# A change to a kernel

A Trainium2 kernel in raw Bass. Each change is traced through the code before it is run; then its result is given, and at the end why.

## The inputs

From the reference program:

~~~python
D_MODEL = 1024
BATCH = 1
SEQ = 1024
DEPTH = 1
D_MIX = D_MODEL
SB_HEAD_DIM = 64
D_SB = D_MIX // 2
SB_HEADS = D_SB // SB_HEAD_DIM
BLOCK_Q = 128
D_LRU = D_MIX // 4
LRU_BLOCKS = 4
LRU_BLOCK = D_LRU // LRU_BLOCKS
LRU_CONV_WIDTH = 4
LRU_C = 8.0
D_CONF = D_MIX // 4
CONF_CONV_WIDTH = 31
D_IN = 3 * D_SB + 2 * D_LRU + 2 * D_CONF
N_GROUPS = 4
EXPERTS_PER_GROUP = 8
N_EXPERTS = N_GROUPS * EXPERTS_PER_GROUP
TOP_K_FINE = 2
D_EXPERT = D_MODEL // 2
MOE_BLOCK = 256
EPS = 1e-6
DEPTH_2 = 2
GRID_W = 64
CTX_LEN = 256
DEEPNORM_ALPHA = (2 * DEPTH_2) ** 0.25
DEEPNORM_BETA = (8 * DEPTH_2) ** -0.25
LN_EPS = 1e-6
N_EVEN = (DEPTH_2 + 1) // 2
N_ODD = DEPTH_2 // 2
GLA_HEADS = 4
GLA_DK = 64
GLA_DV = 128
GLA_QK_W = GLA_HEADS * GLA_DK
GLA_V_W = GLA_HEADS * GLA_DV
GLA_GATE_RANK = 16
GLA_TAU = 16.0
GLA_CHUNK = 64
MLA_HEADS = 8
MLA_NOPE = 64
MLA_ROPE = 32
MLA_V = 64
MLA_Q_RANK = 256
MLA_KV_RANK = 128
MLA_V_W = MLA_HEADS * MLA_V
MLA_SCALE = (MLA_NOPE + MLA_ROPE) ** -0.5
def setup_inputs(seed=0):
    out = dict(first_inputs(seed))
    for name, value in second_inputs(seed + 1).items():
        if name != "x":
            out[name + "_2"] = value
    return out
def setup_inputs(seed=0):
    import zlib
    import numpy as np
    out = dict(_drawn_inputs(seed))
    spreads = {}
    factors = {'k_norm_g': 2.785,
     'lru_ba': 8.0,
     'lru_bx': 6.201,
     'conf_ln_b': 4.255,
     'conf_pw_b': 2.903,
     'ctx_2': 8.0,
     'c_ctx_2': 4.153,
     'ada_b_2': 5.148,
     'gla_b_2': 8.0,
     'gla_norm_g_2': 8.0,
     'mla_q_norm_g_2': 8.0,
     'mla_w_uq_2': 6.905,
     'mla_kv_norm_g_2': 8.0,
     'sgu_b_2': 4.841}
    for name, (base, spread) in spreads.items():
        noise = np.random.default_rng([zlib.crc32(name.encode()), seed]).standard_normal(out[name].shape)
        drawn = base * np.exp(spread * noise) if base else spread * noise
        out[name] = jnp.asarray(drawn.astype(out[name].dtype))
    for name, factor in factors.items():
        out[name] = (out[name] * factor).astype(out[name].dtype)
    return out
~~~

## The kernel

This version passes the check below. Parts that the changes do not touch are left out, as marked.

~~~python
from contextlib import ExitStack
import concourse.bass as bass
from concourse import mybir
F32 = mybir.dt.float32
F32R = mybir.dt.float32r
I32 = mybir.dt.int32
U32 = mybir.dt.uint32
ALU = mybir.AluOpType
ACT = mybir.ActivationFunctionType
AX = mybir.AxisListType.X
ADD, SUB, MUL, MAX, MIN = ALU.add, ALU.subtract, ALU.mult, ALU.max, ALU.min
EPS = 1e-6
# ... lines 13 to 16 left out
    def up(self, *key):
        self.n += self.step
        assert not Signal.settled or self.count[key] == self.n, (self.sem, key)
        self.count[key] = self.n
        return self.sem, self.step
    def at(self, *key):
        return self.sem, self.count[key] if Signal.settled else self.count.get(key, 0)
# ... lines 24 to 26 left out
    def up(self, *key):
        return self.base.up(self.stage, *key)
    def at(self, *key):
        return self.base.at(self.stage, *key)
# ... lines 31 to 42 left out
    def wait_ge(self, sem, value):
        if value > self.had.get(id(sem), 0):
            self.had[id(sem)] = value
            self.e.wait_ge(sem, value)
# ... lines 47 to 51 left out
        self.banks, self.bank, self.before, self.empty = banks, {}, {}, {}
        self.start()
    def start(self):
        self.at, self.held = {}, {}
    def take(self, key, order):
        n = self.at.get(order, 0)
        self.at[order] = n + 1
# ... lines 59 to 61 left out
        self.before[key] = self.held.get(b)
# ... lines 63 to 118 left out
def build(nc, A, out):
    constants_at = {}
    at = 0
# ... lines 122 to 128 left out
    with ctx:
        MEM = ctx.enter_context(nc.sbuf_tensor("mem", [128, 401 * K4 // 2], F32))
# ... lines 131 to 142 left out
        def mem(kb, shape, p=128):
            n = 1
            for s in shape:
                n *= s
            o = round(kb * K4)
            ap = MEM[0:p, o:o + n]
            if len(shape) == 2:
                ap = ap.rearrange("p (a b) -> p a b", a=shape[0])
            if len(shape) == 3:
                ap = ap.rearrange("p (a b c) -> p a b c", a=shape[0], b=shape[1])
            return ap
# ... lines 154 to 199 left out
        class Pieces:
# ... lines 201 to 237 left out
            def split_scalar(self, p, i):
                kb, _, R, n = self.pieces[i]
                w = R // 2 * n
                p.wait_ge(*self.landed(i))
                for q in range(2):
                    h, _ = self.halves(kb, w, q)
                    p.e.activation(h, mem(kb + 8, [R * n])[:, w * q:w * q + w], ACT.Copy).then_inc(*self.hi_done.up(i, q))
# ... lines 245 to 278 left out
        class Turned:
# ... lines 280 to 352 left out
            def split_scalar(self, p, half=None, cs=range(8)):
                for q, c, m in self.blocks(half, cs):
                    s_ = slice(128 * self.g * q, 128 * self.g * q + 128 * m)
                    src, h = PB.ps(self.name, q, c)[:, 0:128 * m], self.dst.hi[c][:, s_]
                    p.wait_ge(*self.pe.at(q, c))
                    if self.shift is None:
                        o = p.e.activation(h, src, ACT.Copy, scale=self.scale[:, c:c + 1])
                    else:
                        if c % 2 and self.mods:
                            p.wait_ge(*self.dve.at("mod", q, c))
                        else:
                            p.then(p.e.activation(src, src, ACT.Identity, scale=self.scale[:, c:c + 1], bias=self.shift[:, c:c + 1]),
                                   self.act, "mod", q, c)
                        o = p.e.activation(h, src, ACT.Copy)
                    o.then_inc(*self.act.up("hi", q, c))
# ... lines 368 to 438 left out
        def norm1_scalar(p):
# ... lines 440 to 443 left out
            WI.split_scalar(p, 0)
            p.wait_ge(*g1_in.at())
            n1.split_scalar(p, 0)
            WI.split_scalar(p, 1)
# ... lines 448 to 535 left out
        def project_scalar(p, lru, conf):
            for k, (j, half) in enumerate(CU):
                if k == 1:
                    n1.split_scalar(p, 1)
# ... lines 540 to 544 left out
                if k >= 2:
                    WI.split_scalar(p, k)
                run(conf, 6 * (k == 3))
            for j in range(4):
# ... lines 549 to 556 left out
                if j == 2:
                    WI.split_scalar(p, 4)
            p.e.preload_act_table_set(LN_EXP)
            for k, (e, half) in enumerate(QKT):
# ... lines 561 to 569 left out
                if k in SPLIT_AT:
                    WI.split_scalar(p, SPLIT_AT[k])
# ... lines 572 to 1062 left out
            rsqrt(p, NR[3 * half + t], PB.ps("on", half, t), 128 * (j1 - j0), on_act, half, t).then_inc(*on_act.up("r", half, t))
# ... lines 1064 to 1071 left out
                                             ).then_inc(*on_dve.up("y", half, j))
            for t, (j0, j1) in enumerate(GROUPS):
                for j in range(j0, j1):
                    p.wait_ge(*on_act.at("hi", half, j))
                    p.e.tensor_tensor(YL[j][:, s0], yt(j)[:, s0], YH[j][:, s0].bitcast(F32), SUB).then_inc(*on_dve.up("lo", half, j))
        def w_out_tensor(p):
            out_norm_tensor(p, 0)
            p.wait_ge(*wo_dve.at(7))
            for i in range(NT):
                p.wait_ge(*on_dve.at("lo", i // 4, 3))
                for q in range(2):
                    ps = take(p, "wo", i, q)
                    for j in range(8):
                        last = mm3(p, ps[:, :], Y2, WO2_, j, slice(128 * i, 128 * i + 128), slice(512 * q, 512 * q + 512), j == 0, j == 7)
                    last.then_inc(*wo_pe.up(i, q))
                if i == 0:
                    out_norm_tensor(p, 1)
        def w_out_scalar(p):
            out_norm_scalar(p, 0)
            for j in range(6, 8):
                split_wo_scalar(p, j)
            out_norm_scalar(p, 1)
        def w_out_vector(p):
            out_norm_vector(p, 0)
            for j in range(4, 8):
                split_wo_vector(p, j)
            for i in range(NT):
                p.wait_ge(*x_in[i].at("again"))
                for q in range(2):
                    s_ = slice(512 * q, 512 * q + 512)
                    p.wait_ge(*wo_pe.at(i, q))
                    p.e.tensor_tensor(X[:, i, s_], PB.ps("wo", i, q), X[:, i, s_], ADD).then_inc(*wo_dve.up("x", i, q))
                    PB.frees(("wo", i, q), wo_dve.at("x", i, q))
                if i == 0:
                    out_norm_vector(p, 1)
                p.wait_ge(*wo_dve.at("x", i, 1))
                bn_row(p, n2_dve, i, X[:, i, :])
# ... lines 1109 to 1115 stand in the diff
        cond_in, bias_in, ada_out = load("cond_in"), load("ada_bias_in"), load("ada_out")
        ada_pe, ada_act, ada_pool_ = sig("ada_pe"), sig("ada_act"), sig("ada_pool")
        def ada_pool(p):
            p.e.dma_start(cnd[:, 0:8], A["c_2"][0].rearrange("(p c) -> p c", c=8)).then_inc(*cond_in.up("c"))
            p.e.dma_start(cnd[:, 8:16], A["c_ctx_2"].rearrange("(p c) -> p c", c=8)).then_inc(*cond_in.up("all"))
            p.wait_ge(*on_pe.at("sum", 1, 2))
            p.e.memset(SCP, 0.0).then_inc(*ada_pool_.up("zero"))
        def ada_silu(p):
            p.wait_ge(*cond_in.at("all"))
            p.wait_ge(*ada_pool_.at("zero"))
            p.e.activation(SCP[:, :, 0:2], cnd.rearrange("p (m c) -> p c m", m=2), ACT.Silu).then_inc(*ada_act.up("silu"))
        def ada_slot(i):
            return slot_in[{184.5: 104}.get(ADA_AT[i][0], ADA_AT[i][0])]
        def ada_fetch(p, i):
            g, k = i // 4, i % 4
            if i >= 5:
                p.wait_ge(*ada_pe.at(i - 5))
            if i == 5:
                p.wait_ge(*n2_pe.at("t", 0, 7))
                p.wait_ge(*h2_out.at(3))
            for h in range(2):
                dst, n0 = mem(ADA_AT[i][h], [2048]), 2048 * g
                for l, (a, b) in enumerate(((n0, min(n0 + 2048, 3072)), (max(n0, 3072), n0 + 2048))):
                    if a < b:
                        p.e.dma_start(dst[:, a - n0:b - n0],
                                      A["ada_w_2"][l].rearrange("(p c) n -> p c n", c=8)[:, 2 * k + h, a - 3072 * l:b - 3072 * l]
                                      ).then_inc(*ada_slot(i).up("ada", i, h, l))
        def ada_landed(i):
            return ada_slot(i).at("ada", i, 1, 0 if i < 4 else 1)
        def ada_sync(p):
# ... lines 1146 to 1151 stand in the diff
            for i in range(2, 12):
                ada_fetch(p, i)
        def ada_tensor(p, i0, i1):
            for i in range(i0, i1):
                g, k = i // 4, i % 4
                ps = take_bank(p, 5 + g, "ada", g) if k == 0 else PB.ps("ada", g)
                if k == 0:
                    p.wait_ge(*ada_act.at("silu"))
                    p.wait_ge(*bias_in.at())
                    for j in range(4):
                        n = 4 * g + j
                        mm(p, ps[32 * j:32 * j + 32, :], cst("ident")[0:12, n:n + 1].broadcast_to([12, 32]), BIA, True, False)
                p.wait_ge(*ada_landed(i))
                for h in range(2):
                    for j in range(4):
                        last = mm(p, ps[32 * j:32 * j + 32, :], SCP[:, 2 * k + h, :], mem(ADA_AT[i][h], [2048])[:, 512 * j:512 * j + 512],
                                  False, k == 3 and h == 1)
                last.then_inc(*ada_pe.up(i))
        def ada_rows(p, g):
            p.wait_ge(*ada_pe.at(4 * g + 3))
            p.then(p.e.activation(ARW[g], PB.ps("ada", g), ACT.Copy), ada_act, "rows", g)
            PB.frees(("ada", g), ada_act.at("rows", g))
            for j in range(4):
                n = 4 * g + j
                p.e.dma_start(ada_d[n // 6, :, 512 * (n % 6):512 * (n % 6) + 512], ARW[g][32 * j:32 * j + 2, :]).then_inc(*ada_out.up(n))
        h2d = nc.dram_tensor("h2d", [T, D], F32).ap()
        y2d = nc.dram_tensor("y2d", [2 * T, D], F32).ap()
        H2T = mem(128, [8, T])
        WR = mem(33, [8, 36])
        G2R = mem(196, [1024])
        H2 = [mem(kb, [D]) for kb in (112, 116, 120, 124, 96, 100, 104, 108)]
        LT = mem(60, [512])
        FEW = (0, 1, 2, 3, 4)
        wr_in, g2_in, h2_out, h2_rest_out = load("wr_in"), load("g2_in"), load("h2_out"), load("h2_rest_out")
        n2_pe, n2_act, n2_dve = sig("n2_pe"), sig("n2_act"), sig("n2_dve")
        def norm2_sync(p):
# ... lines 1188 to 1194 stand in the diff
            p.e.tensor_tensor(sq8, sq8, mvv[:, :, 1], ADD).then_inc(*n2_dve.up("ms"))
            p.wait_ge(*n2_act.at("rs"))
            p.wait_ge(*g2_in.at())
            for q in range(2):
                for j in range(4):
                    i = 4 * q + j
                    if i == 6:
                        p.wait_ge(*ada_pe.at(1))
                    p.e.scalar_tensor_tensor(H2[i], X[:, i, :], rs8[:, i:i + 1], G2R, MUL, MUL).then_inc(*n2_dve.up("h", i))
                for c in range(1, 8, 2):
                    p.wait_ge(*n2_pe.at("t", q, c))
                    p.e.tensor_copy(H2T[:, c, 512 * q:512 * q + 512], PB.ps("h2", q, c)).then_inc(*n2_dve.up("t", q, c))
                    PB.frees(("h2", q, c), n2_dve.at("t", q, c))
        def norm2_scalar(p):
            ada_silu(p)
            p.e.preload_act_table_set(LN_EXP)
            p.wait_ge(*n2_dve.at("ms"))
            rsqrt(p, rs8, sq8, 1, n2_act, "rs").then_inc(*n2_act.up("rs"))
            for q in range(2):
                for j in range(4):
                    i = 4 * q + j
                    p.wait_ge(*n2_dve.at("h", i))
                    p.e.dma_start(h2d[128 * i:128 * i + 128, :], H2[i]).then_inc(*(h2_rest_out if q else h2_out).up(i))
                for c in range(0, 8, 2):
                    p.wait_ge(*n2_pe.at("t", q, c))
                    p.e.activation(H2T[:, c, 512 * q:512 * q + 512], PB.ps("h2", q, c), ACT.Copy).then_inc(*n2_act.up("t", q, c))
                    PB.frees(("h2", q, c), n2_act.at("t", q, c))
            p.wait_ge(*n2_pe.at("logits"))
            p.e.activation(LT[0:36, :], PB.ps("logits")[0:36, :], ACT.Copy)
            p.e.activation(LT[64:100, :], PB.ps("logits")[64:100, :], ACT.Copy).then_inc(*n2_act.up("logits"))
            PB.frees(("logits",), n2_act.at("logits"))
        def norm2_tensor(p):
            ada_tensor(p, 0, 2)
            for q in range(2):
                for c in range(8):
                    ps = take(p, "h2", q, c, order=FEW)
                    for j in range(4):
# ... lines 1232 to 1238 stand in the diff
                for q in range(2):
                    p.wait_ge(*(n2_dve if c % 2 else n2_act).at("t", q, c))
                    last = mm(p, ps[64 * q:64 * q + 36, :], WR[:, c, :], H2T[:, c, 512 * q:512 * q + 512], c == 0, c == 7)
            last.then_inc(*n2_pe.up("logits"))
            p.wait_ge(*n2_act.at("logits"))
            for i in range(NT):
                q0 = 64 * (i // 4)
                ps = PB.ps("tokens", i // 4) if i % 4 else take(p, "tokens", i // 4, order=FEW)
# ... lines 1247 to 1253 stand in the diff
            for s in shape:
                n *= s
            ap = mem(rt_at[0], list(shape))
            rt_at[0] += n / 256
            return ap
        rt_pe, rt_act, rt_dve = sig("rt_pe"), sig("rt_act"), sig("rt_dve")
        L = tmp(8, 36)
        LC, LF = L[:, :, 0:4], L[:, :, 4:36]
        i4 = cst("iota")[:, 0:4].unsqueeze(1).broadcast_to([128, 8, 4])
        i32_ = cst("iota")[:, 0:32].unsqueeze(1).broadcast_to([128, 8, 32])
        x4, x1, x2 = tmp(8), tmp(8), tmp(8)
        mc, ec, oc, sc, wg_ = tmp(8), tmp(8, 4), tmp(8, 4), tmp(8), tmp(8)
        mask, pen, LM = tmp(8, 32), tmp(8, 32), tmp(8, 32)
        m1, m2, o1, o2 = tmp(8), tmp(8), tmp(8, 32), tmp(8, 32)
        G1, G2 = small(8), small(8)
        e2, s2 = tmp(8), tmp(8)
        OO, PR, TOT = tmp(8, 32), tmp(8, 32), tmp(32)
        NV, NVI, CN, ON, BO = tmp(32), tmp(32), tmp(32), tmp(32), tmp(32)
        PO, OV, PS_ = tmp(8, 32), tmp(8, 32), tmp(8, 2)
        EB, EF = tmp(15, 32), tmp(16)
        EI = small(16).bitcast(I32)
        SLOT, BLK, RH, SL = tmp(16), tmp(16), mem(56, [16, NBLK]), mem(34.5, [16, 128])
        ROW, TOK = tmp(NBLK), tmp(NBLK)
        TABS = small(2 * NBLK).bitcast(I32)
        TAB, TROW = TABS[:, 0:NBLK], TABS[:, NBLK:2 * NBLK]
        def onehot(p, o, i, v, n, iota, idx, *key):
            p.then(p.e.tensor_tensor(o, i, bcast(v, n), ALU.is_equal), rt_dve, "eq", *key)
            p.then(p.e.tensor_scalar(o, o, -64.0, 64.0, MUL, ADD), rt_dve, "far", *key)
            p.then(p.e.tensor_tensor(o, o, iota, ADD), rt_dve, "at", *key)
            p.then(p.e.tensor_reduce(idx, o, AX, MIN), rt_dve, "first", *key)
            p.then(p.e.tensor_tensor(o, iota, bcast(idx, n), ALU.is_equal), rt_dve, "hot", *key)
        def whole(p, o, i, n, *key):
            p.then(p.e.tensor_scalar(o, i, 1.0 / n, -0.5 * (n - 1) / n, MUL, ADD), rt_dve, "middle", *key)
            p.then(p.e.tensor_scalar(o, o, 12582912.0, None, ADD), rt_dve, "rounded", *key)
            p.then(p.e.tensor_scalar(o, o, 12582912.0, None, SUB), rt_dve, "whole", *key)
        def router_vector(p):
# ... lines 1290 to 1339 left out
            p.then(e.tensor_tensor(OV, OV, BO.unsqueeze(1).broadcast_to([128, 8, 32]), MUL), rt_dve, "moved")
            p.then(e.tensor_tensor(PO, PO, OV, ADD), rt_dve, "slot")
            p.then(e.tensor_tensor(PO, PO, cst("eidx").unsqueeze(1).broadcast_to([128, 8, 32]), ADD), rt_dve, "place")
            for k, o in enumerate((o1, o2)):
                p.then(e.tensor_tensor(OV, PO, o, MUL), rt_dve, "of", k)
                p.then(e.tensor_reduce(PS_[:, :, k], OV, AX, ADD), rt_dve, "pos", k)
            place_ = PS_.rearrange("p a b -> p (a b)")
            whole(p, BLK, place_, 128, "block")
            e.scalar_tensor_tensor(SLOT, BLK, -128.0, place_, MUL, ADD).then_inc(*rt_dve.up("slot in block"))
            p.then(e.tensor_tensor(RH, cst("iota")[:, 0:NBLK].unsqueeze(1).broadcast_to([128, 16, NBLK]),
                                   BLK.unsqueeze(2).broadcast_to([128, 16, NBLK]), ALU.is_equal), rt_dve, "in block")
            e.tensor_tensor(RH, RH, cst("row").unsqueeze(2).broadcast_to([128, 16, NBLK]), MUL).then_inc(*rt_dve.up("row in block"))
            p.wait_ge(*rt_dve.at("slot in block"))
            for i in range(4):
                s_ = slice(4 * i, 4 * i + 4)
                e.tensor_tensor(SL[:, s_, :], cst("iota").unsqueeze(1).broadcast_to([128, 4, 128]),
                                SLOT[:, s_].unsqueeze(2).broadcast_to([128, 4, 128]), ALU.is_equal).then_inc(*rt_dve.up("in slot", i))
            io15 = cst("iota")[:, 0:15].unsqueeze(2).broadcast_to([128, 15, 32])
            p.then(e.tensor_tensor(EB, NVI.unsqueeze(1).broadcast_to([128, 15, 32]), io15, ALU.is_le), rt_dve, "eb")
            p.then(e.tensor_reduce(EF[:, 0:15], EB, AX, ADD), rt_dve, "ef")
            p.then(e.tensor_scalar(EF[:, 0:15], EF[:, 0:15], 31.0, None, MIN), rt_dve, "ef31")
            p.then(e.tensor_copy(EF[:, 15:16], NVI[:, 31:32]), rt_dve, "en")
            e.tensor_copy(EI, EF).then_inc(*rt_dve.up("ei"))
        def table_vector(p):
            p.wait_ge(*rt_pe.at("tab"))
            ps = PB.ps("tab")[:, 0:NBLK]
            p.then(p.e.tensor_scalar(ROW, ps, 0.0, 8192.0, ALU.is_equal, MUL), rt_dve, "none")
            p.then(p.e.scalar_tensor_tensor(ROW, ps, -1.0, ROW, ADD, ADD), rt_dve, "row")
            PB.frees(("tab",), rt_dve.at("row"))
            whole(p, TOK, ROW, 2, "token")
            p.e.tensor_copy(TAB, TOK).then_inc(*rt_dve.up("tab"))
            p.e.tensor_copy(TROW, ROW).then_inc(*rt_dve.up("rows"))
            for i in range(3):
                WE.split_vector(p, i)
        def router_scalar(p):
            p.wait_ge(*rt_dve.at("ec"))
# ... lines 1376 to 1382 stand in the diff
            p.wait_ge(*rt_dve.at("oo"))
            mm(p, ps[:, 0:256], cst("sltu"), OO.rearrange("p a b -> p (a b)"), True, False)
            p.wait_ge(*rt_dve.at("pr", 7))
            mm(p, ps[:, 0:256], cst("ones"), PR.rearrange("p a b -> p (a b)"), False, True).then_inc(*rt_pe.up("pos"))
            ps = take(p, "tot", order=FEW)
            p.wait_ge(*rt_dve.at("tot"))
            mm(p, ps[:, 0:32], cst("ones"), TOT, True, True).then_inc(*rt_pe.up("tot"))
        def table_tensor(p):
            ps = take(p, "tab", order=FEW)
            for i in range(16):
                p.wait_ge(*rt_dve.at("row in block"))
                p.wait_ge(*rt_dve.at("in slot", i // 4))
                last = mm(p, ps[:, 0:NBLK], SL[:, i, :], RH[:, i, :], i == 0, i == 15)
            last.then_inc(*rt_pe.up("tab"))
# ... lines 1397 to 1404 stand in the diff
        for e in range(NEXP):
            turns += [(e, UW), (e + 1, GW), (e, DW)]
        slots = [RING[i % len(RING)] for i in range(6 * NEXP)]
        slots[-3], slots[-2] = slots[-2], slots[-3]
        pieces, place = [], {}
        for e, (nm, c, n) in turns:
            if e < NEXP:
                for q in range(2):
                    r = slice(c // 2 * q, c // 2 * q + c // 2)
                    place[nm, e, q] = len(pieces)
                    pieces.append((slots[len(pieces)], [(A[nm][0, e].rearrange("(p c) n -> p c n", c=c)[:, r, :], 0, n)],
                                   c // 2, n))
        WE = Pieces("experts", pieces, slot_in)
        XGB = [mem(196, [1024]), mem(192, [1024])]
        XTB = [mem(40, [8, 128]), mem(44, [8, 128])]
        SGB = [mem(48, [512]), mem(50, [512])]
        HDB = [mem(52, [512]), mem(54, [512])]
        HTB = [mem(56, [4, 128]), mem(58, [4, 128])]
        YBE = [mem(60, [1024]), mem(184, [1024])]
        XH = [[rounded(o + 2 * q, 512) for q in range(4)] for o in (40, 176)]
        HH = [[rounded(o + 2 * q, 512) for q in range(2)] for o in (56, 188)]
        rows_in = [load("rows0_in"), load("rows1_in")]
        y_out = [load("y0_out"), load("y1_out")]
        moe_pe, moe_act, moe_dve, moe_pool = sig("moe_pe"), sig("moe_act"), sig("moe_dve"), sig("moe_pool")
        def cols(parts, n):
            return [x[:, 128 * c:128 * c + 128] for x in parts for c in range(n)]
        def experts_sync(p):
            first = {0: [n2_pe.at("t", 1, 7), h2_rest_out.at(7)], 1: [ada_pe.at(7)], 2: [ada_pe.at(8)],
                     3: [ada_pe.at(10)], 4: [n2_pe.at("logits")], 5: [n2_pe.at("logits")], 6: [ada_pe.at(9)]}
            for i in range(len(pieces)):
                WE.fetch(p, i, *first.get(i, []))
                if i == len(pieces) // 2:
                    p.wait_ge(*rt_dve.at("rows"))
                    p.wait_ge(*rt_dve.at("ei"))
                    p.wait_ge(*ada_out.at(11))
                    p.e.dma_start(CXR, A["ctx_2"][0].rearrange("(t p) d -> p t d", p=128)).then_inc(*ctx_in.up())
        def gather(p, n):
            k = n % 2
            if n >= 2:
                p.wait_ge(*moe_pe.at("x", n - 2, 1))
            p.wait_ge(*moe_pool.at(k))
            p.e.indirect_dma_start(out=XGB[k], out_offset=None, in_=h2d,
                                   in_offset=bass.IndirectOffsetOnAxis(ap=TAB[:, n:n + 1].bitcast(U32), axis=0),
                                   bounds_check=T - 1, oob_is_err=False).then_inc(*rows_in[k].up(n))
        def scatter(p, n):
            k = n % 2
            p.wait_ge(*rt_dve.at("rows"))
            p.wait_ge(*moe_act.at("y", n, 1))
            p.e.indirect_dma_start(out=y2d, out_offset=bass.IndirectOffsetOnAxis(ap=TROW[:, n:n + 1].bitcast(U32), axis=0),
                                   in_=YBE[k], in_offset=None, bounds_check=2 * T - 1, oob_is_err=False).then_inc(*y_out[k].up(n))
        def experts_pool(p):
            p.wait_ge(*rt_dve.at("tab"))
# ... lines 1457 to 1462 stand in the diff
                p.wait_ge(*moe_dve.at("hd", e - 2))
                gather(p, e)
                scatter(p, e - 2)
            scatter(p, NEXP - 2)
            p.wait_ge(*moe_pe.at("gu", NEXP - 1, 1, 1))
            moves_pool(p, (2, 3, 4, 5))
            scatter(p, NEXP - 1)
        def experts_tensor(p):
            turn_tensor(p, 0)
            product_tensor(p, 0, 0, None)
            for e in range(NEXP):
                product_tensor(p, e, 1, (lambda: turn_tensor(p, e + 1)) if e + 1 < NEXP else None)
                if e + 1 < NEXP:
                    product_tensor(p, e + 1, 0, lambda: turn_hidden_tensor(p, e))
                else:
                    turn_hidden_tensor(p, e)
                    nC.turn_tensor(p, 0, CTX_ORDER[0:4], order=TURN_BANKS)
                down_tensor(p, e)
        def turn_tensor(p, n):
            k = n % 2
            p.wait_ge(*rows_in[k].at(n))
            for q in range(2):
                ps = take_bank(p, q, "x", n, q)
                for c in range(4):
                    last = p.e.transpose(ps[:, 128 * c:128 * c + 128], XGB[k][:, 4 * q + c::8], cst("ident"))
                last.then_inc(*moe_pe.up("x", n, q))
        def product_tensor(p, n, v, middle):
            hi, lo = cols(XH[n % 2][0:2], 4), cols(XH[n % 2][2:4], 4)
            for q in range(2):
                i = place[("exp_w_gate", "exp_w_up")[v], n, q]
                if q == 0:
                    ps = take_bank(p, 2 + v, "gu", n, v)
                    p.wait_ge(*moe_dve.at("x", n, 1))
                p.wait_ge(*WE.lo_done.at(i, 1))
                x = Two(hi[4 * q:4 * q + 4], lo[4 * q:4 * q + 4])
                for c in range(4):
                    last = mm3(p, ps[:, :], x, WE.two[i], c, slice(0, 128), slice(0, 512), q + c == 0, q == 1 and c == 3)
                last.then_inc(*moe_pe.up("gu", n, v, q))
                WE.frees(i, moe_pe.at("gu", n, v, q))
                if q == 0 and middle is not None:
                    middle()
        def turn_hidden_tensor(p, n):
            ps = take_bank(p, 4, "h", n)
            p.wait_ge(*moe_dve.at("hd", n))
            for j in range(4):
                last = p.e.transpose(ps[:, 128 * j:128 * j + 128], HDB[n % 2][:, j::4], cst("ident"))
            last.then_inc(*moe_pe.up("h", n))
        def down_tensor(p, n):
            h, l = HH[n % 2]
            pss = [take_bank(p, 5 + o, "y", n, o) for o in range(2)]
            p.wait_ge(*moe_dve.at("h", n))
            for q in range(2):
                i = place["exp_w_down", n, q]
                p.wait_ge(*WE.lo_done.at(i, 1))
                x = Two(cols([h], 4)[2 * q:2 * q + 2], cols([l], 4)[2 * q:2 * q + 2])
                for o in range(2):
                    for j in range(2):
                        last = mm3(p, pss[o][:, :], x, WE.two[i], j, slice(0, 128), slice(512 * o, 512 * o + 512),
                                   q + j == 0, q == 1 and j == 1)
                    last.then_inc(*moe_pe.up("y", n, q, o))
                WE.frees(i, moe_pe.at("y", n, q, 1))
        def ahead_scalar(p, i):
            if i + 3 < len(pieces):
                WE.split_scalar(p, i + 3)
        def ahead_vector(p, i):
# ... lines 1528 to 1537 stand in the diff
                product_scalar(p, e, 1, (lambda: turn_scalar(p, e + 1)) if e + 1 < NEXP else None)
                if e + 1 < NEXP:
                    product_scalar(p, e + 1, 0, lambda: turn_hidden_scalar(p, e))
                else:
                    context_norm_scalar(p)
                    turn_hidden_scalar(p, e)
                    WV.split_scalar(p, 1)
                    nC.split_scalar(p, 0, CTX_ORDER[0:4])
                for q in range(2):
                    ahead_scalar(p, place["exp_w_down", e, q])
                    if q:
                        down_scalar(p, e)
        def turn_scalar(p, n):
            for q in range(2):
                p.wait_ge(*moe_pe.at("x", n, q))
                if n >= 2:
                    p.wait_ge(*moe_pe.at("gu", n - 2, 1, 1))
                p.e.activation(XH[n % 2][q], PB.ps("x", n, q), ACT.Copy).then_inc(*moe_act.up("x", n, q))
        def product_scalar(p, n, v, middle):
            for q in range(2):
                ahead_scalar(p, place[("exp_w_gate", "exp_w_up")[v], n, q])
                if q == 0 and middle is not None:
                    middle()
            if v == 0:
# ... lines 1562 to 1567 stand in the diff
            p.wait_ge(*moe_pe.at("h", n))
            if n >= 2:
                p.wait_ge(*moe_pe.at("y", n - 2, 1, 1))
            p.e.activation(HH[n % 2][0], PB.ps("h", n), ACT.Copy).then_inc(*moe_act.up("h", n))
        def down_scalar(p, n):
            k = n % 2
            if n >= 2:
                p.wait_ge(*y_out[k].at(n - 2))
            for o in range(2):
                p.wait_ge(*moe_pe.at("y", n, 1, o))
# ... lines 1578 to 1584 stand in the diff
                if e == NEXP - 6:
                    context_stats_vector(p)
                product_vector(p, e, 1, (lambda: turn_vector(p, e + 1)) if e + 1 < NEXP else None)
                if e + 1 < NEXP:
                    product_vector(p, e + 1, 0, lambda: turn_hidden_vector(p, e))
                else:
                    turn_hidden_vector(p, e)
                for q in range(2):
                    ahead_vector(p, place["exp_w_down", e, q])
        def turn_vector(p, n):
            for q in range(2):
                l = XH[n % 2][2 + q]
                p.wait_ge(*moe_act.at("x", n, q))
                if n >= 2:
                    p.wait_ge(*moe_pe.at("gu", n - 2, 1, 1))
                p.e.tensor_tensor(l, PB.ps("x", n, q), XH[n % 2][q].bitcast(F32), SUB).then_inc(*moe_dve.up("x", n, q))
                PB.frees(("x", n, q), moe_dve.at("x", n, q))
        def product_vector(p, n, v, middle):
            for q in range(2):
                ahead_vector(p, place[("exp_w_gate", "exp_w_up")[v], n, q])
                if q == 0 and middle is not None:
                    middle()
            if v == 1:
                if n == NEXP - 1:
                    nC.center_vector(p)
                p.wait_ge(*moe_pe.at("gu", n, 1, 1))
# ... lines 1611 to 1616 stand in the diff
                    nC.norm_vector(p)
        def turn_hidden_vector(p, n):
            h, l = HH[n % 2]
            p.wait_ge(*moe_act.at("h", n))
            if n >= 2:
                p.wait_ge(*moe_pe.at("y", n - 2, 1, 1))
            p.e.tensor_tensor(l, PB.ps("h", n), h.bitcast(F32), SUB).then_inc(*moe_dve.up("h", n))
            PB.frees(("h", n), moe_dve.at("h", n))
        ov_pe, ov_act, ov_dve, ov_pool = sig("ov_pe"), sig("ov_act"), sig("ov_dve"), sig("ov_pool")
        ov_rows = [load("ov_rows0_in"), load("ov_rows1_in")]
        ov_w = [load("ov_gate_in"), load("ov_up_in"), load("ov_down_in")]
        ov_y = [load("ov_y0_out"), load("ov_y1_out")]
        OVW = [mem(72, [8, 512]), mem(126, [8, 512]), mem(88, [4, 1024])]
        XGO = [mem(188, [1024]), mem(142, [1024])]
        def overflow(p, name, body):
            p.wait_ge(*rt_dve.at("ei"))
            blocks = p.e.value_load(EI[0:1, 15:16], min_val=0, max_val=15)
            p.wait_ge(*moe_pe.at("y", NEXP - 1, 1, 1))
            p.wait_ge(*moe_act.at("y", NEXP - 1, 1))
            for k in range(2):
                p.wait_ge(*y_out[k].at(NEXP - 2 + k))
            had = dict(p.had)
            with p.e.If(blocks > 0):
                body(p)
                p.wait_ge(*ov_pe.at("y", NOV - 1, 1))
                for k in range(2):
                    p.wait_ge(*ov_y[k].at(NOV - 1 - (NOV - 1 - k) % 2))
                p.e.nop()
            p.had = had
        def overflow_sync(p):
            for b in range(NOV):
                if b:
                    p.wait_ge(*ov_pe.at("y", b - 1, 1))
                expert = p.e.value_load(EI[0:1, b:b + 1], min_val=0, max_val=31)
                for v, (nm, c, n) in enumerate((GW, UW, DW)):
                    p.e.dma_start(OVW[v], A[nm][0, bass.ds(expert, 1)].rearrange("a (p c) n -> p (a c) n", c=c)
                                  if not isinstance(p.e, Still) else None).then_inc(*ov_w[v].up(b))
# ... lines 1654 to 1753 left out
        def moves_pool(p, tiles_):
            for i in tiles_:
                p.e.tensor_copy(XC[i], X[:, i, :]).then_inc(*moe_pool.up("moved", i))
        def combine_vector(p, i):
            for q in range(2):
                if q:
                    p.wait_ge(*cb_dve.at(2 * i))
                elif i >= 2:
                    p.wait_ge(*moe_pool.at("moved", i))
# ... lines 1763 to 1790 left out
        def mods_pool(p):
# ... lines 1792 to 1796 left out
            p.wait_ge(*ada_out.at(11))
# ... lines 1798 to 1828 left out
        def context_scalar(p):
            nC.split_scalar(p, 0, CTX_ORDER[4:8])
            WV.split_scalar(p, 0)
            for i in range(2):
                values_out(p, i)
        def even_norms_vector(p):
            for k in range(4):
# ... lines 1836 to 1841 left out
                p.wait_ge(*moe_pool.at("moved", 7))
            nL.split_vector(p, 3)
        def even_norms_scalar(p):
            p.e.preload_act_table_set(LN_EXP)
            for k in range(4):
                nL.stats_scalar(p, k)
                nL.norm_scalar(p, k)
                nL.split_scalar(p, k, range(4))
# ... lines 1850 to 1852 left out
                nL.split_scalar(p, k, range(4, 8))
# ... lines 1854 to 2000 left out
        def even_scalar(p, norms):
            even_elementwise(p, "scalar", WV.split_scalar, norms, gla_ahead_scalar(p))
# ... lines 2003 to 2801 left out
        class Post:
# ... lines 2803 to 2819 left out
            def rows_sync(self, p):
                l = self.layer
                p.wait_ge(*ada_out.at(11))
# ... lines 2823 to 2839 left out
            def split_scalar(self, p):
                self.before(p)
                for j in range(8):
                    if j not in self.made[0]:
                        self.hi_y(p, j)
                for j in range(8):
                    if j not in self.made[1]:
                        self.hi_w(p, j)
# ... lines 2848 to 3045 left out
        def odd_scalar(p):
            nO.split_scalar(p, 0, range(1, 2))
            WD.split_scalar(p, 0)
            nO.split_scalar(p, 0, range(2, 4))
            nO.stats_scalar(p, 1)
            WD.split_scalar(p, 1)
            nO.norm_scalar(p, 1)
            nO.split_scalar(p, 0, range(4, 8))
            nO.split_scalar(p, 1, range(4))
            for i in range(8):
                if i == 4:
                    nO.split_scalar(p, 1, range(4, 8))
# ... lines 3058 to 3060 left out
                if i == 5:
                    WD.split_scalar(p, 2)
# ... lines 3063 to 3065 left out
            for n, (name, j0) in enumerate(CHANNELS):
# ... lines 3067 to 3069 left out
                for j, half in JH:
# ... lines 3071 to 3079 left out
                    if (j, half) == (0, 1):
                        WD.split_scalar(p, 3 + n)
                    if n == 7 and (j, half) == (1, 0):
                        WD.split_scalar(p, 11)
# ... lines 3084 to 3102 left out
        def beside_post0_scalar(p):
            def beside(i):
                if i == 5:
                    nO.stats_scalar(p, 0)
                elif i == 6:
                    nO.norm_scalar(p, 0)
                    nO.split_scalar(p, 0, range(1))
# ... lines 3110 to 3243 left out
        od = out[0].rearrange("(t p) d -> p t d", p=128)
        out_done = load("out_done")
        def out_sync(p):
            for i in range(NT):
                for s_ in post1.columns(i):
                    p.wait_ge(*post1.done(i, s_))
                    p.e.dma_start(od[:, i, s_], post1.x(i)[:, s_]).then_inc(*out_done.up(i, s_.start))
            p.wait_ge(*out_done.at(7, 512))
            kept(p)
            p.wait_ge(*h2_out.at(3))
            p.wait_ge(*h2_rest_out.at(7))
            p.wait_ge(*ada_out.at(11))
            for k in range(2):
                p.wait_ge(*y_out[k].at(NEXP - 2 + k))
        def sync(e):
            p = On(e)
            prologue_sync(p)
            project_sync(p)
            attention_sync(p)
            ada_sync(p)
            experts_sync(p)
            even_ahead_sync(p)
            overflow(p, "sync", overflow_sync)
            even_sync(p)
            gla_sync(p)
            up_sync(p)
            latent_done(p)
            post0.rows_sync(p)
            odd_sync(p)
            out_sync(p)
        def tensor(e):
            p = On(e)
            p.wait_ge(*consts_in.at())
            conf = conf_tensor(p)
            project_tensor(p, lru_tensor(p), conf)
            attention_tensor(p, conf)
# ... lines 3280 to 3287 stand in the diff
            even_tensor(p, latents_tensor(p))
            gla_tensor(p)
            up_tensor(p)
            latent_tensor(p)
            post0.tensor3(p)
            odd_tensor(p)
            post1.tensor3(p, ((4, 5, 6, 7, 0, 1, 2), (3,)))
        def scalar(e):
            p = On(e)
            norm1_scalar(p)
            conf = conf_scalar(p)
            project_scalar(p, lru_scalar(p), conf)
            attention_scalar(p, conf)
            w_out_scalar(p)
            norm2_scalar(p)
            router_scalar(p)
            experts_scalar(p)
            context_scalar(p)
            overflow(p, "scalar", overflow_scalar)
            even_norms_scalar(p)
            even_scalar(p, latents_scalar(p))
            gla_scalar(p)
            up_scalar(p)
            latent_scalar(p)
            post0.split_scalar(p)
            post0.scalar(p, beside_post0_scalar(p))
            odd_scalar(p)
            post1.scalar(p)
        def vector(e):
            p = On(e)
            norm1_vector(p)
            conf = conf_vector(p)
            project_vector(p, lru_vector(p), conf)
            attention_vector(p, conf)
            w_out_vector(p)
            norm2_vector(p)
# ... lines 3324 to 3380 left out
~~~

## The check

Each version is built for the chip and then run in the instruction-level simulator with its race detector on. The run must end, and the outputs must be finite and agree with the reference within bounds. A version can fail by a data race, a semaphore race, a deadlock, NaN or inf, wrong values, a read of memory that it has not written, or a refusal by the build. The simulator fills memory that was never written with NaN and refuses most reads of bytes that still belong to an earlier tile.

## Change 1, to the kernel above

~~~diff
--- before.py
+++ after.py
@@ -1109,7 +1109,7 @@
         ada_d = nc.dram_tensor("ada_d", [2, 2, 3072], F32).ap()
         cnd = small(16)
         SCP = mem(192.5, [8, 32])
-        BIA = mem(62, [512], p=12)
+        BIA = mem(194, [512], p=12)
         ARW = [mem(kb, [512]) for kb in (32, 51.5, 53.5)]
         ADA_AT = [(144, 152), (184.5, 104), (64, 72), (80, 88), (160, 168), (112, 120), (184.5, 176), (64, 72), (80, 88), (160, 168), (112, 120),
                   (184.5, 176)]
@@ -1146,6 +1146,7 @@
             p.wait_ge(*on_dve.at("y", 1, 3))
             ada_fetch(p, 0)
             p.wait_ge(*on_pe.at("sum", 1, 2))
+            p.e.dma_start(BIA, A["ada_b_2"].rearrange("l (h n) -> (l h) n", n=512)).then_inc(*bias_in.up())
             ada_fetch(p, 1)
             p.e.dma_start(G2R, A["norm2_g"].broadcast_to([128, 1024])).then_inc(*g2_in.up())
             norm2_sync(p)
@@ -1188,7 +1189,6 @@
             p.wait_ge(*wo_pe.at(7, 1))
             p.e.dma_start(WR[:, :, 0:4], A["router_coarse"][0].rearrange("(p c) g -> p c g", c=8)).then_inc(*wr_in.up("c"))
             p.e.dma_start(WR[:, :, 4:36], A["router_fine"][0].rearrange("(p c) g -> p c g", c=8)).then_inc(*wr_in.up("all"))
-            p.e.dma_start(BIA, A["ada_b_2"].rearrange("l (h n) -> (l h) n", n=512)).then_inc(*bias_in.up())
         def norm2_vector(p):
             p.wait_ge(*n2_dve.at("mv", 7))
             p.then(p.e.tensor_tensor(sq8, mvv[:, :, 0], mvv[:, :, 0], MUL), n2_dve, "sq")
@@ -1232,7 +1232,8 @@
                         p.wait_ge(*n2_dve.at("h", 4 * q + j))
                         last = p.e.transpose(ps[:, 128 * j:128 * j + 128], H2[4 * q + j][:, c::8], cst("ident"))
                     last.then_inc(*n2_pe.up("t", q, c))
-                ada_tensor(p, 2 + q, 3 + q)
+                if q == 0:
+                    ada_tensor(p, 2, 3)
             ps = take(p, "logits", order=FEW)
             p.wait_ge(*wr_in.at("all"))
             for c in range(8):
@@ -1247,7 +1248,7 @@
                 last = p.e.transpose(ps[:, 36 * (i % 4):36 * (i % 4) + 36], LT[q0:q0 + 36, 128 * (i % 4):128 * (i % 4) + 128],
                                      cst("ident")[q0:q0 + 36, q0:q0 + 36])
             last.then_inc(*n2_pe.up("tokens"))
-            ada_tensor(p, 4, 9)
+            ada_tensor(p, 3, 7)
         rt_at = [34.5]
         def tmp(*shape):
             n = 1
@@ -1376,7 +1377,7 @@
             p.e.activation(ec, ec, ACT.Exp).then_inc(*rt_act.up("ec"))
             p.wait_ge(*rt_dve.at("d2"))
             p.e.activation(e2, e2, ACT.Exp).then_inc(*rt_act.up("e2"))
-            for g in range(3):
+            for g in range(2):
                 ada_rows(p, g)
         def router_tensor(p):
             ps = take(p, "pos", order=FEW)
@@ -1397,8 +1398,6 @@
         def rows_pool(p):
             p.wait_ge(*n2_dve.at("h", 7))
             p.e.memset(XGB[0], 0.0).then_inc(*moe_pool.up(0))
-            p.wait_ge(*ada_pe.at(11))
-            p.e.memset(XGB[1], 0.0).then_inc(*moe_pool.up(1))
         RING = [96, 64, 80, 112, 128, 144, 160]
         GW, UW, DW = ("exp_w_gate", 8, 512), ("exp_w_up", 8, 512), ("exp_w_down", 4, 1024)
         turns = [(0, GW)]
@@ -1457,6 +1456,8 @@
             p.wait_ge(*h2_out.at(3))
             p.wait_ge(*h2_rest_out.at(7))
             gather(p, 0)
+            p.wait_ge(*ada_pe.at(11))
+            p.e.memset(XGB[1], 0.0).then_inc(*moe_pool.up(1))
             gather(p, 1)
             mods_pool(p)
             for e in range(2, NEXP):
@@ -1528,10 +1529,11 @@
             if i + 3 < len(pieces):
                 WE.split_vector(p, i + 3)
         def experts_scalar(p):
-            for i in range(3):
+            for i in range(2):
                 WE.split_scalar(p, i)
+            ada_rows(p, 2)
+            WE.split_scalar(p, 2)
             p.wait_ge(*rt_dve.at("tab"))
-            p.wait_ge(*ada_out.at(11))
             turn_scalar(p, 0)
             product_scalar(p, 0, 0, None)
             for e in range(NEXP):
@@ -1562,6 +1564,8 @@
                 p.wait_ge(*moe_pe.at("gu", n, 0, 1))
                 if n >= 2:
                     p.wait_ge(*moe_dve.at("hd", n - 2))
+                else:
+                    p.wait_ge(*ada_out.at(11))
                 p.e.activation(SGB[n % 2], PB.ps("gu", n, 0), ACT.Silu).then_inc(*moe_act.up("silu", n))
                 PB.frees(("gu", n, 0), moe_act.at("silu", n))
         def turn_hidden_scalar(p, n):
@@ -1578,7 +1582,6 @@
                 p.e.activation(YBE[k][:, 512 * o:512 * o + 512], PB.ps("y", n, o), ACT.Copy).then_inc(*moe_act.up("y", n, o))
                 PB.frees(("y", n, o), moe_act.at("y", n, o))
         def experts_vector(p):
-            p.wait_ge(*ada_out.at(11))
             turn_vector(p, 0)
             product_vector(p, 0, 0, None)
             for e in range(NEXP):
@@ -1611,6 +1614,8 @@
                 p.wait_ge(*moe_act.at("silu", n))
                 if n >= 2:
                     p.wait_ge(*moe_pe.at("h", n - 2))
+                else:
+                    p.wait_ge(*ada_out.at(11))
                 p.e.tensor_tensor(HDB[n % 2], PB.ps("gu", n, 1), SGB[n % 2], MUL).then_inc(*moe_dve.up("hd", n))
                 PB.frees(("gu", n, 1), moe_dve.at("hd", n))
                 if n == NEXP - 1:
@@ -3280,8 +3285,9 @@
             w_out_tensor(p)
             norm2_tensor(p)
             router_tensor(p)
+            ada_tensor(p, 7, 9)
+            table_tensor(p)
             ada_tensor(p, 9, 12)
-            table_tensor(p)
             experts_tensor(p)
             context_tensor(p)
             overflow(p, "tensor", overflow_tensor)
~~~

### Trace

1. Hunks in order.
   - `BIA` moves from 62..64 KB to 194..196 KB.
   - Its DMA moves from `norm2_sync` (after `wo_pe.at(7, 1)`) to `ada_sync`, after `on_pe.at("sum", 1, 2)`. Semaphore `bias_in`.
   - `norm2_tensor` runs product 2 between the transposes, and product 3 moves behind the tokens: `ada_tensor(p, 3, 7)`. Banks 5 and 6.
   - `router_scalar` keeps `ada_rows` 0 and 1; row 2 (bank 7, `ARW[2]`) moves between `WE.split_scalar` 1 and 2.
   - The `XGB[1]` memset (192..196) and its `ada_pe.at(11)` move into `experts_pool`, after `gather(p, 0)`.
   - `ada_out.at(11)` leaves the heads of `experts_scalar` and `experts_vector`; it now stands before the `SGB` and `HDB` writes for n < 2.
   - PE order becomes router, products 7 and 8, table, products 9 to 11.

2. `BIA` at 194..196. Neighbours are `SCP`, 8*32 floats, at 192.5..193.5, `G2R` from 196, and ada buffer 1 at 184.5..192.5. None overlaps. The 12 partitions by 512 floats are filled by the same rearranged DMA, and `mm(... BIA ...)` waits `bias_in.at()` at i = 0, 4 and 8. What held 194..196 during the output norm is in left-out lines. The sync queue has waited both `on_dve.at("y", 1, 3)` and `on_pe.at("sum", 1, 2)` by then, so the norm's squares and its `NR` scales are finished whichever of them sat there. `SCP` below and `G2R` above are opened after the sum wait too. Nothing printed contradicts the new place.

3. Does `XGB[1]` overwrite `BIA` too soon? It spans 192..196, covering part of ada buffer 11, `SCP` and `BIA`. The last `BIA` read is at i = 8 and the last `SCP` read at i = 11. The memset still stands behind `p.wait_ge(*ada_pe.at(11))`, and the Trainium skill's TensorE page states that matmuls complete in program order. `gather(p, 1)` waits `moe_pool.at(k)` after the memset. The increments stay 0, 1, then "moved" on Pool, so the recorded counts keep their order. Closed.

4. Prefetches against the new PE order. Fetch i waits `ada_pe.at(i - 5)`: 5 on 0 (plus the first transposes and `h2_out`), 6 on 1, 7 on 2, 8 on 3, 9 on 4, 10 on 5, 11 on 6. PE runs 0, 1, transposes q=0, 2, transposes q=1, logits, tokens, 3..6, router, 7, 8, table, 9..11. Each fetch depends on a product at least five earlier, so no cycle forms there. Vector's `H2[6]` waits `ada_pe.at(1)`, ahead of all transposes.
   Buffer 3 (80..96) now lives longer. Its next writers are fetch 8, which waits `ada_pe.at(3)`, and piece 2 (slot 80), which waits `ada_pe.at(8)`. Piece 1 (64) waits 7, piece 3 (112) waits 10, piece 6 (160) waits 9. Pieces 4 and 5 lie on `H2T` and buffer 0, and wait the logits, which follow product 0 on PE. Every slot semaphore's next DMA is thus behind a product that consumed the previous one.

5. Could the engines wait in a circle? Scalar: `ec`, `e2`, then `ada_rows(1)` waits `ada_pe.at(7)`. Product 7 stands behind `router_tensor`, which waits vector's "oo", "pr" and "tot". Vector needs scalar's `e2` at most, which is issued before the rows. Then `table_tensor` waits "row in block" and "in slot", pure vector work in the printed lines. Products 9 to 11 need fetches issued before `experts_sync`. Scalar splits 0 and 1 wait for pieces behind `h2_rest_out.at(7)` and `ada_pe.at(7)`; `ada_rows(2)` waits product 11; split 2 waits a piece behind `ada_pe.at(8)`. Vector's split 2 in `table_vector` comes after "tab" and "rows" were signalled, so it holds back nothing that product 11 needs.
   Pool: `gather(p, 0)`, then product 11, then `mods_pool` waiting `ada_out.at(11)`, which scalar reaches without Pool. The line of waits ends.

6. What did the removed `ada_out.at(11)` protect? `ARW` is 32..34, 51.5..53.5 and 53.5..55.5. `turn_scalar(0)` and `turn_vector(0)` write `XH[0]` at 40..48, clear of it. `SGB` is 48..50 and 50..52, `HDB` 52..54 and 54..56: `SGB[1]` meets `ARW[1]`, `HDB[0]` meets both, `HDB[1]` meets `ARW[2]`. The added `else` branches wait `ada_out.at(11)` for n = 0 and 1 right before those writes. `HH[0]` starts at 56, beyond 55.5.
   `ada_rows` issues its DMAs in g order 0, 1, 2, so the full count means all twelve landed. On scalar, row 2's DMAs are issued before `product_scalar`, so its new wait can be met.

7. That wait also implied that product 11 was done. Who relied on it? `XH[1]` at 176..184 and `HH[1]`/`YBE[1]` at 184..192 overlay ada buffer 11. `turn_scalar(1)` waits `moe_pe.at("x", 1, q)`; those transposes follow product 11 on PE and `rows_in[1]`, itself behind the memset. `turn_vector(1)` waits the scalar half. `HH[1]` and `YBE[1]` wait later PE counts. The order survives.

8. Router temporaries: total up to `BLK` is 3472 floats, so `ROW` and `TOK` begin near 48.06. `XH[0]` overlays 40..48, with `SL` up to 42.5 and `EF` below 47.94. Scalar still waits `rt_dve.at("tab")`, behind `rt_pe.at("tab")` and behind "ei" in the same count. `SGB[0]` over `ROW` waits the first gate product, which needs `moe_dve.at("x", 0, 1)`, after "rows". `ARW[0]` overlaps `WR` (33..34.1), last read by the logits; `ada_rows(0)` comes after scalar's own logits copy. Good.

9. PSUM: ada rows take banks 5, 6, 7; the `FEW` takes use 0..4, so moving the table ahead of products 9 to 11 leaves no shared bank. `down_tensor` takes 5 and 6, freed by `ada_rows` 0 and 1. Bank 7 is freed by row 2, later than before, but on a scalar path that step 5 shows reaching its end. `take_bank`'s body is left out.

10. Forecast: no fault found. The riskiest new access is `BIA`'s DMA at 194..196; behind it `on_dve.at("y", 1, 3)` and `on_pe.at("sum", 1, 2)` close the earlier life, and `p.wait_ge(*ada_pe.at(11))` before the `XGB[1]` memset closes the later one. The remaining doubt is the unseen layout around 194. The version is expected to pass.

Verdict before the run: it passes the check (chance of passing: 80 in 100).

### Result

The version passed the check. It also gave the right result on a Trainium2 chip.

## Why change 1 passed

A near version failed with a semaphore race:

~~~text
SemaphoreRace: Activation (I-12763) waits for semaphore $153 ada_out >= 128, which can be met by Activation (I-12734) (incremented it to 16), Activation (I-12735) (incremented it to 32), Activation (I-12736) (incremented it to 48), Activation (I-12737) (incremented it to 64), Activation (I-12741) (incremented it to 80), Activation (I-12742) (incremented it to 96), Activation (I-12743) (incremented it to 112), Activation (I-12744) (incremented it to 128) and also by Activation (I-12741) (incremented it to 80), Activation (I-12742) (incremented it to 96), Activation (I-12743) (incremented it to 112), Activation (I-12744) (incremented it to 128), Activation (I-12754) (incremented it to 144), Ac [cut]
~~~

From that version to this one:

~~~diff
--- before.py
+++ after.py
@@ -1535,5 +1535,4 @@
             WE.split_scalar(p, 2)
             p.wait_ge(*rt_dve.at("tab"))
-            p.wait_ge(*ada_out.at(7))
             turn_scalar(p, 0)
             product_scalar(p, 0, 0, None)
@@ -1566,4 +1565,6 @@
                 if n >= 2:
                     p.wait_ge(*moe_dve.at("hd", n - 2))
+                else:
+                    p.wait_ge(*ada_out.at(11))
                 p.e.activation(SGB[n % 2], PB.ps("gu", n, 0), ACT.Silu).then_inc(*moe_act.up("silu", n))
                 PB.frees(("gu", n, 0), moe_act.at("silu", n))
@@ -1582,5 +1583,4 @@
                 PB.frees(("y", n, o), moe_act.at("y", n, o))
         def experts_vector(p):
-            p.wait_ge(*ada_out.at(7))
             turn_vector(p, 0)
             product_vector(p, 0, 0, None)
~~~

The place most easily broken is the wait on `ada_out`. `ada_rows` increments it by 16 per DMA, four DMAs per row group, twelve in all, to 192. The change drops `p.wait_ge(*ada_out.at(11))` from the heads of `experts_scalar` and `experts_vector`, while `SGB` (48 to 52 KB) and `HDB` (52 to 56 KB) overlay `ARW[1]` and `ARW[2]`, the sources of those DMAs.

The near version waited `ada_out.at(7)`, which is 128, at both heads. Its message says a wait for >= 128 on Activation "can be met by" the first eight increments and "also by" a set that leaves out the first four and takes in I-12754, printed as reaching 144. `ada_rows(p, 2)` issues its DMAs before that wait, and nothing orders their increments after those of group 0, so an increment of group 2 can stand in for one of group 0. The DMA page gives the rule: a DMA's engines finish independently, and with several DMAs in flight on one semaphore an intermediate count does not tell which have landed.

The passing version removes both waits and adds `p.wait_ge(*ada_out.at(11))` in an `else` branch before the `SGB` write; the diff does not touch the same wait before the `HDB` write, so the near version already had it. 192 is the full total, so only all twelve can meet it.

The trace in hindsight. The forecast was right. Step 6 decided it: the overlaps of `SGB` and `HDB` with `ARW`, the waits before those writes, and the full count. Its "in g order 0, 1, 2, so the full count means all twelve landed" holds: `at(11)` is the running count that `up(11)` recorded, and it is the full total because group 2 is issued last. Twelve DMAs at 16 make 192. The trace never asked whether a partial count would be ambiguous, which is what the near version shows.

Step 2 rested on left-out lines for what held 194 to 196 before, and step 9 on the left-out `take_bank`; the pass settles both for the simulator, and the right result on the chip agrees.

To carry over. When a wait on a semaphore shared by several DMAs in flight is moved or lowered, check that every increment it does not count is ordered after the wait or after the increments it counts; otherwise a partial count can be met by a later DMA's increments.
